# A change to a kernel

A Trainium2 kernel in raw Bass. Each change is traced through the code before it is run; then its result is given, and at the end why.

## The inputs

From the reference program:

~~~python
D_MODEL = 1024
BATCH = 1
SEQ = 256
DEPTH = 1
CTX_LEN = 256
GRID_W = 64
MIX_W = D_MODEL
F_W = MIX_W // 2
F_GROUPS = 4
F_GROUP_W = F_W // F_GROUPS
DN_W = MIX_W - F_W
DN_HEADS = 4
DK = DN_W // DN_HEADS
DV = DN_W // DN_HEADS
QK_W = DN_HEADS * DK
V_W = DN_HEADS * DV
CONV_CH = 2 * QK_W + V_W
W_IN = F_W + CONV_CH + V_W + 4 * DN_HEADS
CONV_K = 3
CHUNK = 64
N_GROUPS = 4
EXPERTS_PER_GROUP = 8
N_EXPERTS = N_GROUPS * EXPERTS_PER_GROUP
TOP_K = 2
D_EXPERT = D_MODEL // 2
MOE_BLOCK = 128
EPS = 1e-6
DEPTH_2 = 2
N_MEM = 256
ROPE_THETA = 500000.0
Q_BLOCK = 128
MLA_HEADS = 8
MLA_NOPE = 64
MLA_ROPE = 32
MLA_V = 64
MLA_Q_LORA = 384
MLA_KV_LORA = 256
SGU_GROUPS = 4
SGU_GROUP_DIM = 64
SGU_WIDTH = SGU_GROUPS * SGU_GROUP_DIM
SGU_CHUNK = 128
DIFF_HEADS = 4
DIFF_QK_DIM = 32
DIFF_V_DIM = 2 * DIFF_QK_DIM
DIFF_ROT = (2 * DIFF_QK_DIM) // 4 // 2
MIX_WIDTH = MLA_HEADS * MLA_V + SGU_WIDTH + DIFF_HEADS * DIFF_V_DIM
P_CQ = MLA_Q_LORA
P_CKV = MLA_KV_LORA
P_KR = MLA_ROPE
def setup_inputs(seed=0):
    out = dict(first_inputs(seed))
    for name, value in second_inputs(seed + 1).items():
        if name != "x":
            out[name + "_2"] = value
    return out
def setup_inputs(seed=0):
    import zlib
    import numpy as np
    out = dict(_drawn_inputs(seed))
    spreads = {}
    factors = {'c_ctx': 3.241,
     'b_mod': 3.002,
     'norm1_g': 4.751,
     'onorm_g': 5.153,
     'norm2_g': 4.104,
     'b_group': 34.559,
     'b_router': 6.402,
     'mla_cq_g_2': 8.0,
     'mla_ckv_g_2': 4.325,
     'diff_lam_k1_2': 3.22,
     'diff_lam_k2_2': 3.563,
     'ffn_conv_b_2': 5.746,
     'sgu_norm_g_2': 3.955,
     'sgu_b_s_2': 4.087,
     'diff_sub_g_2': 3.681}
    for name, (base, spread) in spreads.items():
        noise = np.random.default_rng([zlib.crc32(name.encode()), seed]).standard_normal(out[name].shape)
        drawn = base * np.exp(spread * noise) if base else spread * noise
        out[name] = jnp.asarray(drawn.astype(out[name].dtype))
    for name, factor in factors.items():
        out[name] = (out[name] * factor).astype(out[name].dtype)
    return out
~~~

## The kernel

This version passes the check below. Parts that the changes do not touch are left out, as marked.

~~~python
from contextlib import ExitStack
import concourse.bass as bass
from concourse import mybir
F32 = mybir.dt.float32
I32 = mybir.dt.int32
ALU = mybir.AluOpType
ACT = mybir.ActivationFunctionType
AX = mybir.AxisListType
P = 128
D = 1024
T = 256
TT = T // P
KC = D // P
# ... lines 14 to 19 left out
SLOT = 2048
SLOTS = 12
# ... lines 22 to 27 left out
LAYERS = 2
SLOTN = 64
PAIRS = NEXP // 2
# ... lines 31 to 38 stand in the diff
S_EXP = 6
PAIRED = [k for k in range(2, 1 + 6 * LAYERS) if k % 2 == 0 or k < 6 * LAYERS - 2]
C_FIRST = 2 * P + 16 + N_FREQ
S_PRE = S_MOD_A + S_IN + S_MOD_B + S_OUT
BASE = 4
# ... lines 44 to 48 left out
    at, out = 0, {}
# ... lines 50 to 63 left out
def constants():
    import numpy as np
    c = np.zeros((P, N_CST), np.float32)
    def put(name, a):
        o, n = CST[name]
        c[:, o:o + n] = np.asarray(a, np.float64).reshape(P, n)
# ... lines 70 to 84 left out
    put("invf", np.tile(np.concatenate([f1, f2]), (P, 1)))
    put("first4", np.tile(np.arange(4, 0, -1), (P, 1)))
    put("first8", np.tile(np.arange(8, 0, -1), (P, 1)))
    put("iota", np.tile(np.arange(SLOTN), (P, 1)))
    return c, np.ascontiguousarray(dft, np.float32)
def trunk_kernel(nc, stream, par_d, row_d, cst_d, dft_d, xc_d, mem_d, pos_d, sguw_d, out_d):
    ctx = ExitStack()
    with ctx:
        def sb(name, shape, dt=F32):
            return ctx.enter_context(nc.sbuf_tensor(name, shape, dt))
        def sem(name):
            return ctx.enter_context(nc.semaphore(name))
        ring = sb("ring", [P, SLOTS, SLOT])
        cst = sb("cst", [P, N_CST])
        par = sb("par", [P, N_PAR])
        row = sb("row", [P, N_ROW])
        xT = sb("xT", [P, KC, T])
        small = sb("small", [P, 1600])
# ... lines 103 to 108 stand in the diff
            for d in dims:
                n *= d
            v = t[:, at:at + n]
            if len(dims) == 2:
                v = v.rearrange("p (a b) -> p a b", a=dims[0])
            elif len(dims) == 3:
                v = v.rearrange("p (a b c) -> p a b c", a=dims[0], b=dims[1])
            return v
# ... lines 117 to 135 left out
        def bank(b, *dims):
            n = 1
            for d in dims:
                n *= d
            k = -(-n // 512)
            v = ps[:, b:b + k, :].rearrange("p a b -> p (a b)")[:, 0:n]
            if len(dims) == 2:
                v = v.rearrange("p (a b) -> p a b", a=dims[0])
            elif len(dims) == 3:
                v = v.rearrange("p (a b c) -> p a b c", a=dims[0], b=dims[1])
            return v
        def over(a, shape, axis=1):
            return a.unsqueeze(axis).to_broadcast(shape)
# ... lines 149 to 166 left out
        cvec, rst = S(36), S(TT)
# ... lines 168 to 174 left out
        r1v = S(7, TT)
# ... lines 176 to 182 left out
        def A(at, *dims):
            return view(arena, at, *dims)
# ... lines 185 to 234 left out
        sq = A(2048, KC, T)
# ... lines 236 to 267 left out
        memn, km = [view(ring[:, (BASE + LATE + n) % SLOTS, :], 0, KC, T) for n in range(2)]
        vm = view(ring[:, (BASE + LATE + 2) % SLOTS, :], 0, TT, D)
# ... lines 270 to 288 stand in the diff
        proj_ps, proj_ev = sem("proj_ps"), sem("proj_ev")
        conv_ok, act_ok = sem("conv_ok"), sem("act_ok")
        l2_sq, l2_ps = sem("l2_sq"), sem("l2_ps")
        gate_v, gate_a, gate_ps = sem("gate_v"), sem("gate_a"), sem("gate_ps")
# ... lines 293 to 299 left out
        vt_ok, ks_ps, r_ok, t2_ps, v2_ok, vc_ok, st_ps, s_ok = [
            sem("ch_" + n) for n in ("vtok", "ks", "r", "t", "v2", "v", "st", "s")]
# ... lines 302 to 308 stand in the diff
        y_ps, ylow_ok, tr_ps, yhigh_ok = sem("y_ps"), sem("ylow_ok"), sem("tr_ps"), sem("yhigh_ok")
        hidT_ok, selT_ok = sem("hidT_ok"), sem("selT_ok")
        selw_ps = sem("selw_ps")
        rank_dn = sem("rank_dn")
        full2 = [sem(f"slot_full_late{i}") for i in range(LATE)]
        late_ps, late_ev, memN_ok = sem("late_ps"), sem("late_ev"), sem("memN_ok")
        shB_ok, sh_ps = [sem("shift_" + n) for n in ("in", "ps")]
        xq_ok, xs_ps, xr_ok, xc_ok, hc_ok = [sem("norm_" + n) for n in ("sq", "sum", "root", "x", "h")]
        y_sum, yg_ok = sem("proj_y"), sem("proj_yg")
        xp_ok = sem("norm_pairs")
        cq_ok, cs_ps, cv_ok, sm_ok = sem("cv_sq"), sem("cv_sum"), sem("cv_ok"), sem("small_root")
        free2 = sem("slots_free_late")
# ... lines 321 to 323 left out
        sc_ps, max_ok, exp_ok, p_ok, pt_ps, pt_ev, o2_ps, o2_ev = [
            sem("at_" + n) for n in ("sc", "max", "exp", "p", "pt", "ptev", "o", "oev")]
# ... lines 326 to 331 stand in the diff
            return 12 * l + (u if u < 4 else 4 + (u - 4) // 2 if u < 12 else u - 4)
        def blocks(v):
            v = v.rearrange("p (c h m) -> p h c m", c=KC, h=2)
            return v[:, 0, 0:4], v[:, 0, 4:8], v[:, 1, 0:4], v[:, 1, 4:8]
        def products(b):
            return bank(b, 8, P)
        hs2 = A(6656, 4, 4, P)
        wq = [A(10752, 4, 4, P), A(2048, 4, 4, P)]
        def sums_at(l, part, n):
            return W_SUMS * l + SUMS_AT[part] + n
        def joins_at(l, part, n):
            return W_JOINS * l + JOINS_AT[part] + n
        def y_at(l, part, n):
            return Y_SUMS * l + Y_AT[part] + n
        def win_slot(l):
            return out_slot(l, 0) - 9 - (KV_HEADS[l] + 4) // 2
        def out_slot(l, k):
            return up_slot(l, 0) - (14, 4)[k] - (2 if l + 1 < LAYERS else 0)
        def up_slot(l, i):
            n = KV_START // 2
            for k in range(l + 1):
# ... lines 353 to 359 stand in the diff
        def _(sp):
            sp.dma_start(par[:, 0:N_FIRST], par_d[:, 0:N_FIRST]).then_inc(ld_first, 16)
            sp.dma_start(cst[:, 0:C_FIRST], cst_d[:, 0:C_FIRST]).then_inc(ld_first, 16)
            for n in (0, 1, 2, 3, 4, S_MOD_A, 5, 6, 7):
                sp.dma_start(ring[:, n, :], stream[n]).then_inc(full[n], 16)
            sp.dma_start(cst[:, C_FIRST:], cst_d[:, C_FIRST:]).then_inc(ld_cst, 16)
            sp.dma_start(row[:, :], row_d).then_inc(ld_cst, 16)
            sp.dma_start(ring[:, S_MOD_A + 1, :], stream[S_MOD_A + 1]).then_inc(full[S_MOD_A + 1], 16)
            sp.dma_start(par[:, N_FIRST:], par_d[:, N_FIRST:]).then_inc(ld_par, 16)
            for n in range(S_MOD_A + 2, SLOTS):
                sp.dma_start(ring[:, n, :], stream[n]).then_inc(full[n], 16)
            for n in range(SLOTS, S_PRE):
                sp.wait_ge(free, pre_slot(n) + 1 if n < SLOTS + BASE else n - BASE + 1)
                sp.dma_start(ring[:, pre_slot(n), :], stream[n]).then_inc(full[pre_slot(n)], 16)
            def moe_slot(j):
                return ring[:, (BASE + j) % SLOTS, :]
            for j in range(SLOTS):
                if j < SLOTS - BASE:
                    sp.wait_ge(o_ps, 2)
                else:
                    sp.wait_ge(free, S_PRE - SLOTS + j + 1)
                sp.dma_start(moe_slot(j), stream[S_PRE + j]).then_inc(full[(BASE + j) % SLOTS], 16)
            with sp.Fori(1, PAIRS) as i:
                for j in range(SLOTS):
                    sp.wait_ge(free, i * SLOTS + (S_PRE + j + 1 - SLOTS))
                    sp.dma_start(moe_slot(j), stream[i * SLOTS + (S_PRE + j)]).then_inc(full[(BASE + j) % SLOTS], 16)
            sp.wait_ge(rounds_ok, 1)
            rounds = sp.value_load(rounds_i[0:1, 0:1], min_val=1, max_val=T // SLOTN)
            with sp.If(rounds > 1):
                with sp.Fori(1, rounds) as r:
                    with sp.Fori(0, PAIRS) as i:
                        for j in range(SLOTS):
                            sp.wait_ge(free, r * S_MOE + i * SLOTS + (S_PRE + j + 1 - SLOTS))
                            sp.dma_start(moe_slot(j), stream[i * SLOTS + (S_PRE + j)]).then_inc(full[(BASE + j) % SLOTS], 16)
# ... lines 394 to 396 left out
            for j in range(LATE):
                sp.wait_ge(free, rounds * S_MOE + (S_PRE + j + 1 - SLOTS))
                sp.dma_start(late_slot(j), stream[S_PRE + S_MOE + j]).then_inc(full2[j], 16)
            with sp.Fori(0, n2 // LATE - 1) as r:
                for j in range(LATE):
                    sp.wait_ge(free2, r * LATE + (j + 1))
# ... lines 403 to 419 left out
        def _(pool):
            nc.gpsimd.memset(arena[:, 6144:12960], 0.0).then_inc(zeroed, 1)
            def tt(out, a, b, op=ALU.mult):
                return nc.gpsimd.tensor_tensor(out, a, b, op)
            steps = [0]
            def link(ins):
                steps[0] += 1
                ins.then_inc(pl_step, 1)
                pool.wait_ge(pl_step, steps[0])
# ... lines 429 to 432 left out
            pool.wait_ge(free, SLOTS)
            nc.gpsimd.memset(bB, 0.0)
            nc.gpsimd.memset(bF, 0.0).then_inc(fill_ok, 1)
            for k in range(4):
                pool.wait_ge(exp_ok2, 9 + k)
                tt(gQ[:, k], gQ[:, k], over(C(f"cum{k % 2}"), full_h)).then_inc(gq_ok, 1)
# ... lines 439 to 451 left out
            for s in range(1, 4):
                v = bF[:, 8 * s + 4:8 * s + 8, :]
                tt(v, v, over(beta[:, 1, s ^ 1, :], full_h, 2)).then_inc(fsp_ok, 1)
# ... lines 455 to 463 left out
            def pair_sums(k):
                for c in (2, 4):
                    pool.wait_ge(xq_ok, 8 * k + c + 2)
                    i = tt(sq[:, 0:2, :], sq[:, 0:2, :], sq[:, c:c + 2, :], ALU.add)
# ... lines 468 to 474 stand in the diff
                    mem_gain(memn, 1)
# ... lines 476 to 483 left out
            def link(ins):
                reached(mark(ins))
            return link, mark, reached
        def new_signal(eng):
            counts = {}
            def signal(ins, s, wait=True):
                counts[s.name] = counts.get(s.name, 0) + 1
                ins.then_inc(s, 1)
                if wait:
                    eng.wait_ge(s, counts[s.name])
                return counts[s.name]
            return signal
        @block.tensor
        def _(pe):
# ... lines 498 to 501 left out
            def mm(out, lhsT, rhs, start=True, stop=True, inc=None, tr=False, skip=False):
                if tr:
                    i = nc.tensor.transpose(out, lhsT, rhs)
                else:
                    i = nc.tensor.matmul(out, lhsT, rhs, start=start, stop=stop, skip_group_check=skip)
                if inc is not None:
                    i.then_inc(inc, 1)
                elif pend[0]:
                    i.then_inc(free2 if late[0] else free, pend[0])
                    pend[0] = 0
                return i
            def arrive():
                n = pos[0]
                pos[0] += 1
                if late[0]:
                    pe.wait_ge(full2[n % LATE], 16 * (n // LATE + 1))
                    return BASE + n % LATE
                pe.wait_ge(full[pre_slot(n)], 16 * pre_turn(n))
                return pre_slot(n)
            def release():
                pend[0] += 1
# ... lines 523 to 535 left out
            def job_b(s, src, t0, lo, n, tiles=1, kc=KC, width=None):
                b = job_bank()
                for t in range(tiles):
                    for c in range(kc):
                        last = c == kc - 1
# ... lines 541 to 956 left out
            def gather():
                for c in range(KC):
                    for t in range(TT):
                        mm(bank(0, KC, P)[:, c, :], h2tok[:, t, c * P:c * P + P],
                           sel[:, t].rearrange("p e n -> p (e n)"), t == 0, t == 1,
                           inc=g_ps if c % 4 == 3 and t else None)
# ... lines 963 to 969 left out
            with pe.Fori(0, rounds) as r:
                with pe.Fori(0, PAIRS // 2) as i:
                    for q in range(2):
# ... lines 973 to 977 left out
                        for j in range(4):
# ... lines 979 to 981 left out
                            for c in range(KC):
                                if j == 0 and c % 4 == 0:
                                    pe.wait_ge(hG_ok, at(2, 1 + c // 4))
                                for e in range(2):
                                    last = c == KC - 1
# ... lines 987 to 996 left out
                        for k in range(4):
                            mm(bank(0, 4, P)[:, k, :], hid[:, k * P:k * P + P], ident, tr=True,
                               inc=tr_ps if k == 3 else None)
                        pe.wait_ge(swt_ok, at(1, 1))
                        pe.wait_ge(hG_ok, at(2, 4))
                        for t in range(TT):
                            mm(bank(1, T)[:, t * P:t * P + P], selw[:, t].rearrange("p e n -> p (e n)"), ident, tr=True,
                               inc=selw_ps if t else None)
# ... lines 1005 to 1031 left out
            def late_a(s, half, mov, h_at=None, within=None):
                b = late_bank()
                for c in range(KC):
                    if within and c == 2:
                        within()
                    if h_at is not None:
                        pe.wait_ge(hc_ok, h_at + c + 1)
                    mm(bank(b, T), wA(s, c, half), mov[:, c, :], c == 0, c == KC - 1, late_ps if c == KC - 1 else None)
            def late_b(s, src, toks, lo, n, kc=KC, width=None, within=None):
                b = late_bank()
                for i, t in enumerate(toks):
                    for c in range(kc):
                        if within and c == 2:
                            within()
                        last = c == kc - 1
# ... lines 1047 to 1050 left out
            def mem_kv(l, n, src=memn, wait=None, within=None):
                for _ in range(n):
# ... lines 1053 to 1063 left out
                    if j % 2:
                        release()
            def sums(k):
                for c in (0, 1, 6, 7) if k in PAIRED else range(KC):
                    if k in PAIRED and c < 2:
                        pe.wait_ge(xp_ok, PAIRED.index(k) + 1)
# ... lines 1070 to 1076 stand in the diff
                        one, two = (mov, wt) if flip else (wt, mov)
                        mm(products(b)[:, r, :], one[:, c, :], two[:, c, :], c == 0, c == 3, inc if c == 3 else None)
                product(0, a11, src[:, 0:4, 0:P])
                product(1, a12, src[:, 4:8, 0:P])
                pe.wait_ge(wsum_ok, ready)
# ... lines 1082 to 1087 stand in the diff
                l, o = (k - 2) // 6, (k - 2) % 6 // 2
                assert pos[0] == out_slot(l, o)
                for n in range(4):
                    s = arrive()
                    if n in (1, 2):
                        seven((5, 2)[n - 1], s, src, hs, ws[n - 1], sums_at(l, ("mix", "mem")[o], n + 1), y_sum)
# ... lines 1094 to 1118 left out
            for l in range(LAYERS):
# ... lines 1120 to 1154 left out
                def turn(k):
# ... lines 1156 to 1158 left out
                    if k < 2:
                        for c in range(2):
                            for t in range(TT):
                                mm(bank(b, 2, T)[:, c, t * P:t * P + P],
                                   dt_[:, t, k * 256 + c * P:k * 256 + c * P + P], ident, tr=True,
                                   inc=tq_ps if c and t else None)
                    else:
                        src = qt if k < 6 else kc
                        for hh in range(2):
                            hd = 2 * ((k - 2) % 4) + hh
                            for t in range(TT):
                                mm(bank(b, 2, T)[0:MLA_D, hh, t * P:t * P + P],
                                   src[:, t, hd * MLA_D:hd * MLA_D + MLA_D], ident, tr=True,
                                   inc=tq_ps if hh and t else None)
# ... lines 1173 to 1239 left out
                for t in range(TT):
                    for g in range(4):
                        mm(bank(2, TT * 4, 64)[:, 4 * t + g, :], sguw[:, g, :], zt[:, t, 256 + 64 * g:256 + 64 * g + 64],
                           inc=mix_ps if t and g == 3 else None)
# ... lines 1244 to 1334 left out
                def up_first():
# ... lines 1336 to 1339 left out
                    for w in range(2):
                        s = arrive()
                        for half in range(2):
                            for c in range(KC):
                                last = c == KC - 1
                                if ahead and w + half == 0:
                                    pe.wait_ge(xq_ok, 8 * (n0 + 4) + c + 1)
                                elif half == 0 and w == int(ahead):
                                    pe.wait_ge(hc_ok, h0 + 16 + c + 1)
# ... lines 1349 to 1353 left out
                def up(i):
                    assert pos[0] == up_slot(l, i)
                    for w in range(2):
                        s = arrive()
                        n = joins_at(l, "ffn", 2 * (i - 1) + w)
                        if i > 1:
# ... lines 1360 to 1383 stand in the diff
                    sums(n0 + 5)
        @block.scalar
        def _(act):
# ... lines 1387 to 1390 left out
            signal = new_signal(act)
# ... lines 1392 to 1400 left out
            def squares(dst, src, after=None):
# ... lines 1402 to 1404 left out
                A_(dst, src, ACT.Square).then_inc(sq_ok, 1)
            def evac_squares(y):
                norms[0] += 1
                for j in range(KC):
                    b = take()
                    i = A_(sq[:, j, :], bank(b, T), ACT.Square)
                    if j == KC - 1:
                        i.then_inc(sq_ok, 1)
# ... lines 1413 to 1415 left out
            def norm_root(dst=rs[:, 0:T]):
                act.wait_ge(ss_ps, norms[0])
# ... lines 1418 to 1422 left out
            A_(sqA[:, :, 0:T], ctxT, ACT.Square).then_inc(sq_ok, 1)
# ... lines 1424 to 1611 left out
            A_(memsq, memN, ACT.Square).then_inc(mem_sq, 1)
# ... lines 1613 to 1637 left out
            for i, t in enumerate((1, 0)):
                act.wait_ge(o_ps, i + 1)
                A_(sqo[:, t], bank(t, H1, P), ACT.Square).then_inc(o_sq, 1)
# ... lines 1641 to 1644 left out
            for c in range(KC):
                act.wait_ge(proj_ev, 22 + c)
# ... lines 1647 to 1659 stand in the diff
                with act.Fori(0, PAIRS // 2) as i:
                    for q in range(2):
# ... lines 1662 to 1682 left out
            def x_squares(x_at, g=None):
                for c in range(KC):
                    act.wait_ge(xc_ok, x_at + c + 1)
                    if g is not None:
                        nc.scalar.mul(xg[:, c, :], xT[:, c, :], g[:, c:c + 1])
                    A_(sq[:, c, :], xT[:, c, :], ACT.Square).then_inc(xq_ok, 1)
            def x_root(k):
                act.wait_ge(xs_ps, k + 1)
# ... lines 1691 to 1703 stand in the diff
                    i.then_inc(yg_ok, 1)
            def gap(k, x_at, l):
                x_root(k)
                if l < LAYERS:
                    evac_kv(l, KV_GAP[0] + 1)
                x_squares(x_at, PR(f"ffn_pre{l - 1}") if l == LAYERS else None)
# ... lines 1710 to 1721 left out
            for l in range(LAYERS):
# ... lines 1723 to 1732 left out
                act.wait_ge(cb_ok, joins_at(l, "win", 1))
                A_(sq[:, 0:5, :], cv, ACT.Square).then_inc(cq_ok, 1)
# ... lines 1735 to 1845 left out
                for i in range(FFN_PAIRS):
                    f = FFN_PAIRS * l + i
                    q = i % 2
                    if i == 0:
# ... lines 1850 to 1855 stand in the diff
                            act.wait_ge(cb_ok, joins_at(l, "ffn", 2 * (i - 1) + k // 2 + 1))
                        a = A_(ca[:, q, k, :], cb[:, q, k, :] if i else bank(2 + k // 2, 2, T)[:, k % 2, :], ACT.Identity,
                               bias=PR(f"fbias{l}")[:, ch:ch + 1], scale=PR(f"fconv{l}", 3, 44)[:, 1, ch:ch + 1])
                    a.then_inc(tap_ok, 1)
                    act.wait_ge(conv2_ok, f + 1)
                    A_(ca[:, q, 0:2, :], ca[:, q, 0:2, :], ACT.Gelu_apprx_tanh).then_inc(gelu_ok, 1)
# ... lines 1862 to 1866 left out
            for n in range(2):
                act.wait_ge(xc_ok, 16 + 24 * LAYERS - 4 + 4 * n)
# ... lines 1869 to 1871 left out
        def _(dve):
            V = nc.vector
            link, mark, reached = new_step(dve, v_step)
            signal = new_signal(dve)
            MUL, ADD, SUB, MAX = ALU.mult, ALU.add, ALU.subtract, ALU.max
            def tt(out, a, b, op=MUL):
                return V.tensor_tensor(out, a, b, op)
# ... lines 1879 to 2115 left out
            for t in (1, 0):
                tt(otok[:, t], bank(t, H1, P), over(osum[:, t, :], full_h, 2)).then_inc(tok_ok, 1)
# ... lines 2118 to 2123 left out
            for c in range(KC):
# ... lines 2125 to 2144 left out
                if c > 1:
                    dve.wait_ge(sq_ok, c + 2)
                    i = tt(sq[:, 0, :], sq[:, 0, :], sq[:, c - 1, :], ADD)
                    if c < KC - 1:
                        link(i)
                    else:
# ... lines 2151 to 2157 stand in the diff
                i = stt(logits[:, t, :], bank(7, 76)[:, 4 + 36 * t:40 + 36 * t], rst[:, t:t + 1], cvec)
            link(i)
            def col(v, n):
                return over(v, [P, TT, n], 2)
# ... lines 2162 to 2171 left out
            first_max(r8b, m1, r8a, r8c, "first8", 8)
            link(stt(r8a, r8b, NEG, r8a))
            first_max(r8c, m2, r8a, r8c, "first8", 8)
            link(tt(r8a, r8b, r8c, ADD))
            for t in range(TT):
                i = tt(routed[:, t, :].rearrange("p (g e) -> p g e", g=4), over(r4b[:, t, :], [P, 4, 8], 2),
# ... lines 2178 to 2184 stand in the diff
            def pair(v, at):
                return v[:, :, at].unsqueeze(3).to_broadcast([P, TT, 2, SLOTN])
            iota = C("iota").unsqueeze(1).unsqueeze(1).to_broadcast([P, TT, 2, SLOTN])
            tt(sel, iota, pair(rank_next, slice(0, 2)), ALU.is_equal).then_inc(sel_ok, 1)
# ... lines 2189 to 2194 left out
            signal(V.tensor_copy(rounds_i[:, :], rounds_f[:, 0:1]), rounds_ok)
            def shifted(p, k):
                tt(hG[:, p, 4 * k:4 * k + 4, :], bank(k, 4, P),
                   over(mods[:, 3 * KC + 4 * k:3 * KC + 4 * k + 4, 0], [P, 4, P], 2), ADD).then_inc(hG_ok, 1)
# ... lines 2199 to 2205 stand in the diff
            link(V.reciprocal(w1, w1))
            link(tt(w2, w1, dd))
# ... lines 2208 to 2263 left out
            for l in range(LAYERS):
# ... lines 2265 to 2267 left out
                def token_sums(v, to=hs):
                    b11, b21, b12, b22 = v[:, 0:4, 0:P], v[:, 4:8, 0:P], v[:, 0:4, P:T], v[:, 4:8, P:T]
# ... lines 2270 to 2273 left out
                def weight_sums(n, to):
                    dve.wait_ge(full2[n % LATE], 16 * (n // LATE + 1))
                    a11, a12, a21, a22 = blocks(ring[:, (BASE + n % LATE) % SLOTS, :])
                    link(tt(to[:, 0], a21, a22, ADD))
                    tt(to[:, 2], a11, a21, SUB)
                    link(tt(to[:, 1], to[:, 0], a11, SUB))
                    tt(to[:, 3], a12, to[:, 1], SUB).then_inc(wsum_ok, 1)
                def halves(v):
                    return v.rearrange("p (a t) -> p a t", a=2)
                def join(b, low, high, w):
                    m = products(b)
                    two = [P, 2, P]
                    u = halves(ub[:, w])
                    link(V.tensor_copy(first_p[:, w], m[:, 0, :]))
                    link(tt(low, over(first_p[:, w], two), m[:, 1:3, :], ADD))
                    link(tt(u, over(low[:, 1], two), m[:, 5:7, :], ADD))
                    tt(low[:, 1], u[:, 0], m[:, 3, :], ADD)
                    tt(high, over(u[:, 1], two), m[:, 4:6, :], ADD).then_inc(cb_ok, 1)
# ... lines 2292 to 2314 left out
                def rotate(x1, x2, c, s, o1, o2, t, put=None):
# ... lines 2316 to 2319 left out
                    put = put or (lambda v: v)
# ... lines 2321 to 2417 left out
                def out_sums(v, o):
# ... lines 2419 to 2422 left out
                    for n in range(2):
                        dve.wait_ge(y_sum, y_at(l, ("mix", "mem")[o], n + 2))
# ... lines 2425 to 2430 left out
                dve.wait_ge(hc_ok, 24 * l + 16)
# ... lines 2432 to 2434 left out
                for u in range(12, 16):
                    if u < 14:
                        dve.wait_ge(y_sum, y_at(l, "q", u - 11))
# ... lines 2438 to 2444 left out
                if l + 1 == LAYERS:
                    dve.wait_ge(up_ps, (UP_SUMS + 1) * l + 1)
                    tt(bank(2, 2, T), bank(2, 2, T), over(rs[:, 0:T], [P, 2, T])).then_inc(hc_ok, 1)
                fw = PR(f"fconv{l}", 3, 44)
                def side_taps(i):
                    q = i % 2
                    dve.wait_ge(tap_ok, FFN_PAIRS * l + i + 1)
                    for side in range(2):
                        for k in range(4):
                            ch = 2 * i + k % 2 + 22 * (k // 2)
                            src = cb[:, q, k, :] if i else bank(2 + k // 2, 2, T)[:, k % 2, :]
                            dst = ca[:, q, k, 1:T] if side == 0 else ca[:, q, k, 0:T - 1]
                            src = src[:, 0:T - 1] if side == 0 else src[:, 1:T]
                            ins = stt(dst, src, fw[:, 2 * side, ch:ch + 1], dst)
# ... lines 2459 to 2483 stand in the diff
def tiles(w, n):
    k, m = w.shape
    return w.reshape(k // 128, 128, m // n, n).transpose(2, 1, 0, 3).reshape(m // n, 128, -1)
def kernel(**inputs):
    import numpy as np
    import concourse.bacc as bacc
# ... lines 2490 to 2492 left out
    at = [0]
    def put(t):
        stream[at[0]:at[0] + t.shape[0], :, :t.shape[2]] = t
        at[0] += t.shape[0]
# ... lines 2497 to 2506 left out
        put(np.stack([tiles(w, 512) for w in a["w_down"][0, pair]], 1).reshape(4, P, SLOT))
    put(tiles(a["mem_w_kv_2"][0], 256)[:KV_START // 2])
    for l in range(LAYERS):
# ... lines 2510 to 2513 left out
        win, kv = tiles(wp, 256), tiles(a["mem_w_kv_2"][l], 256)
# ... lines 2515 to 2520 left out
        put(tiles(a["mem_w_q_2"][l], 256))
        put(tiles(a["mem_w_o_2"][l], 256))
        if l + 1 < LAYERS:
            ahead = tiles(a["mem_w_kv_2"][l + 1], 256)
            put(ahead[:2])
        up, down = tiles(a["ffn_w_up_2"][l], 256), a["ffn_w_down_2"][l]
# ... lines 2527 to 2535 stand in the diff
    par = np.zeros((P, N_PAR), np.float32)
# ... lines 2537 to 2570 left out
    arrays = {
        "stream": stream, "par": par, "row": row, "cst": cst, "dft": dft,
        "xc": np.stack([chan(a["ctx"][0]), chan(a["x"][0])]),
        "mem": chan(a["mem_2"][0]),
# ... lines 2575 to 2581 stand in the diff
        args.append(nc.dram_tensor(k, v.shape, mybir.dt.from_np(v.dtype), kind="ExternalInput").ap())
    out = nc.dram_tensor("out_y", (P, KC, T), F32, kind="ExternalOutput").ap()
# ... lines 2584 to 2587 left out
~~~

## The check

Each version is built for the chip and then run in the instruction-level simulator with its race detector on. The run must end, and the outputs must be finite and agree with the reference within bounds. A version can fail by a data race, a semaphore race, a deadlock, NaN or inf, wrong values, a read of memory that it has not written, or a refusal by the build. The simulator fills memory that was never written with NaN and refuses most reads of bytes that still belong to an earlier tile.

## Change 1, to the kernel above

~~~diff
--- before.py
+++ after.py
@@ -31,8 +31,8 @@
 FFN_PAIRS = DFF // 256
 LATE = 9
 UP_SUMS = 2 * (FFN_PAIRS - 1)
-W_SUMS, SUMS_AT = UP_SUMS + 15, {"win": 0, "mix": 5, "q": 8, "mem": 11, "ffn": 14}
-W_JOINS, JOINS_AT = UP_SUMS + 10, {"win": 0, "mix": 4, "q": 6, "mem": 8, "ffn": 10}
+W_SUMS, SUMS_AT = UP_SUMS + 15 + FFN_PAIRS, {"win": 0, "mix": 5, "q": 8, "mem": 11, "ffn": 14}
+W_JOINS, JOINS_AT = UP_SUMS + 14, {"win": 0, "mix": 4, "q": 6, "mem": 8, "ffn": 10, "down": 10 + UP_SUMS}
 Y_SUMS, Y_AT = 18, {"win": 0, "mix": 4, "q": 8, "mem": 10, "ffn": 14}
 KV_START, KV_HEADS, KV_GAP = 4, (8, 4), (1, 2, 1)
 S_MOD_A, S_MOD_B, S_IN, S_OUT = 8, 16, 10, 4
@@ -103,6 +103,7 @@
         ipos = sb("ipos", [P, TT], I32)
         rounds_i = sb("rounds_i", [P, 1], I32)
         arena = sb("arena", [P, 21504])
+        extra = sb("extra", [P, 4096])
         ps = ctx.enter_context(nc.psum_tensor("ps", [P, 8, 512], F32))
         def view(t, at, *dims):
             n = 1
@@ -270,19 +271,24 @@
         qm = A(12800, KC, T)
         cat2, yb2 = A(8704, KC, T), A(6656, KC, T)
         ca = A(8704, 2, 4, T)
-        fT = A(10752, 2, 2, T)
+        f_all = [A(6656 + 512 * i, 2, T) for i in range(4)] + [A(10752 + 512 * i, 2, T) for i in range(2)] \
+            + [view(extra, 512 * i, 2, T) for i in range(5)]
+        f_sums = [view(extra, 2560 + 512 * i, 4, P) for i in range(3)]
         xg = A(8704, KC, T)
         warm = S(1)
         hs = A(11776, 4, 4, P)
         ws = [A(13824 + 2048 * w, 4, 4, P) for w in range(2)]
         cb = A(17920, 2, 4, T)
         ub, first_p = A(19968, 2, T), A(20480, 2, P)
+        wf = [ws[1], A(2048, 4, 4, P), ws[0]]
+        ffn_out = A(17920, KC, T)
+        down_bank = (0, 1, 2, 4, 5, 6, 7)
         ld_first, ld_par, ld_cst, ld_x, ld_mem, ld_dft, ld_sgu, out_done = [
             sem(n) for n in ("ld_first", "ld_par", "ld_cst", "ld_x", "ld_mem", "ld_dft", "ld_sgu", "out_done")]
         full = [sem(f"slot_full{i}") for i in range(SLOTS)]
         free = sem("slots_free")
         v_step, a_step, zeroed = sem("v_step"), sem("a_step"), sem("zeroed")
-        sq_ok, ss_ps, x_ok = sem("sq_ok"), sem("ss_ps"), sem("x_ok")
+        sq_ok, ss_ps = sem("sq_ok"), sem("ss_ps")
         root_ok = sem("root_ok")
         first_v, first_a, mod_ps, mods_ok = sem("first_v"), sem("first_a"), sem("mod_ps"), sem("mods_ok")
         modrow_ok, modt_ps = sem("modrow_ok"), sem("modt_ps")
@@ -302,7 +308,6 @@
         aq_ok, qe_ok = sem("q_aq"), sem("q_e")
         o_ps, o_sq, osum_ok, o_ok = [
             sem("o_" + n) for n in ("ps", "sq", "sum", "ok")]
-        rt_v, rt_a = sem("rt_v"), sem("rt_a")
         gu_ps, sg_ok, hid_ok, moe_ps = sem("gu_ps"), sem("sg_ok"), sem("hid_ok"), sem("moe_ps")
         tok_ps, rank_ps, zeros_ok, rounds_ok = sem("tok_ps"), sem("rank_ps"), sem("zeros_ok"), sem("rounds_ok")
         sel_ok, swt_ok, g_ps, hG_ok = sem("sel_ok"), sem("swt_ok"), sem("g_ps"), sem("hG_ok")
@@ -326,6 +331,7 @@
         ln_ok, mix_ps, ob_ok = sem("ln_ok"), sem("mix_ps"), sem("ob_ok")
         ot_ok = sem("ot_ok")
         memn_ok = sem("memn_ok")
+        dn_ps, third_ok = sem("ffn_down"), sem("ffn_third")
         up_ps, tap_ok, conv2_ok, gelu_ok, f_ok, wsum_ok, cb_ok = [
             sem("ffn_" + n) for n in ("up", "tap", "conv", "gelu", "f", "sums", "joined")]
         def outs_at(l, u):
@@ -353,7 +359,21 @@
                 n += 23 + (KV_HEADS[k] + 4) // 2 + (2 if k + 1 < LAYERS else 0)
                 if k < l:
                     n += 3 * FFN_PAIRS + 2
-            return n + (3 * i - 1 if i else 0)
+            return n + 2 * i
+        def ffn_slot(l, n):
+            return up_slot(l, 1) + n
+        def down_blocks(v):
+            v = v.rearrange("p (k h q m) -> p h k q m", k=2, h=2, q=4)
+            return v[:, 0, 0], v[:, 0, 1], v[:, 1, 0], v[:, 1, 1]
+        def ffn_blocks(l, n):
+            slot = ring[:, (BASE + ffn_slot(l, n) % LATE) % SLOTS, :]
+            return (blocks if n < UP_SUMS else down_blocks)(slot)
+        def up_done(l, n):
+            return (UP_SUMS + 1) * l + n + 2 + l // (LAYERS - 1)
+        def down_done(l, i):
+            return (FFN_PAIRS - 2) * l + i + 1
+        def third_at(l, n):
+            return (UP_SUMS + FFN_PAIRS) * l + n + 1
         turn_bank = (1, 3, 4, 1)
         block = ctx.enter_context(nc.Block())
         @block.sync
@@ -468,7 +488,33 @@
                     if c == 2:
                         link(i)
                 i.then_inc(xp_ok, 1)
+            def ffn(l):
+                def third(n):
+                    j = ffn_slot(l, n)
+                    pool.wait_ge(full2[j % LATE], 16 * (j // LATE + 1))
+                    if n == 0:
+                        pool.wait_ge(hc_ok, 24 * l + 24)
+                    elif 3 <= n < UP_SUMS + 3:
+                        pool.wait_ge(up_ps, up_done(l, n - 3))
+                    elif n >= UP_SUMS + 3:
+                        pool.wait_ge(dn_ps, down_done(l, n - UP_SUMS - 3))
+                    a11, a12, a21, a22 = ffn_blocks(l, n)
+                    tt(wf[n % 3][:, 2], a11, a21, ALU.subtract).then_inc(third_ok, 1)
+                for n in range(3):
+                    third(n)
+                for i in range(FFN_PAIRS):
+                    if i:
+                        third(2 * i + 1)
+                        third(2 * i + 2)
+                    f = FFN_PAIRS * l + i
+                    pool.wait_ge(gelu_ok, f + 1)
+                    pool.wait_ge(conv2_ok, f + 1)
+                    tt(f_all[i], ca[:, i % 2, 0:2, :], ca[:, i % 2, 2:4, :]).then_inc(f_ok, 1)
+                for n in range(UP_SUMS + 3, UP_SUMS + FFN_PAIRS):
+                    third(n)
             for k in PAIRED:
+                if k % 6 == 0:
+                    ffn(k // 6 - 1)
                 pair_sums(k)
                 if k == 3:
                     pool.wait_ge(late_ps, LATE_JOBS["kv_end0"])
@@ -1070,7 +1116,7 @@
                     else:
                         pe.wait_ge(xq_ok, 8 * k + c + 1)
                     mm(bank(3, T), ones, sq[:, c, :], c == 0, c == KC - 1, xs_ps if c == KC - 1 else None)
-            def seven(b, s, src, hsum, wsum, ready, done, flip=False):
+            def seven(b, s, src, hsum, wsum, ready, done, flip=False, third=None):
                 a11, a12, a21, a22 = blocks(ring[:, s % SLOTS, :])
                 def product(r, wt, mov, inc=None):
                     for c in range(4):
@@ -1082,6 +1128,8 @@
                 product(4, a22, hsum[:, 3])
                 product(5, wsum[:, 0], hsum[:, 0])
                 product(2, wsum[:, 1], hsum[:, 1])
+                if third is not None:
+                    pe.wait_ge(third_ok, third)
                 product(6, wsum[:, 2], hsum[:, 2])
                 product(3, wsum[:, 3], src[:, 4:8, P:T], done)
             def out_proj(k, src, chunk_ready):
@@ -1360,24 +1408,53 @@
                             pe.wait_ge(cb_ok, n - 1)
                         elif w:
                             pe.wait_ge(conv2_ok, FFN_PAIRS * l + 1)
-                        seven(2 * w, s, h, hs, ws[w], sums_at(l, "ffn", 2 * (i - 1) + w + 2), up_ps)
+                        at = 2 * (i - 1) + w
+                        seven(2 * w, s, h, hs, wf[at % 3], sums_at(l, "ffn", at + 2), up_ps, third=third_at(l, at))
                         release()
-                def down(i):
-                    f = FFN_PAIRS * l + i
-                    s = arrive()
-                    pe.wait_ge(f_ok, f + 1)
-                    for o in range(KC):
-                        for k in range(2):
-                            mm(bank(4 + o // 2, 2, T)[:, o % 2, :],
-                               ring[:, s % SLOTS, k * 1024 + o * P:k * 1024 + o * P + P], fT[:, i % 2, k, :],
-                               i == 0 and k == 0 and o % 2 == 0, False, skip=True,
-                               inc=y_sum if i == FFN_PAIRS - 1 and k and o % 2 else None)
-                    release()
+                def down(steps):
+                    slots = [arrive() for _ in steps]
+                    for i, s in zip(steps, slots):
+                        assert BASE + (ffn_slot(l, UP_SUMS + i)) % LATE == s
+                    tail = len(steps) > 1
+                    def product(i, s, r, p):
+                        at = UP_SUMS + i
+                        a11, a12, a21, a22 = down_blocks(ring[:, s % SLOTS, :])
+                        f, fs, w = f_all[i], f_sums[i % 3], wf[at % 3]
+                        wt, mov = {0: (a11, f[:, 0, 0:P]), 1: (a12, f[:, 1, 0:P]), 2: (w[:, 1], fs[:, 1]),
+                                   3: (w[:, 3], f[:, 1, P:T]), 4: (a22, fs[:, 3]), 5: (w[:, 0], fs[:, 0]),
+                                   6: (w[:, 2], fs[:, 2])}[r]
+                        last = r == 2 and (tail or p == 3)
+                        mm(ps[:, down_bank[r], p * P:p * P + P], wt[:, p, :], mov, i == 0 and p == 0, False, skip=True,
+                           inc=None if not last else dn_ps if not tail else y_sum if i == steps[-1] else None)
+                    def sums_ready(i):
+                        pe.wait_ge(wsum_ok, sums_at(l, "ffn", UP_SUMS + i + 2))
+                        pe.wait_ge(third_ok, third_at(l, UP_SUMS + i))
+                    for i in steps:
+                        pe.wait_ge(f_ok, FFN_PAIRS * l + i + 1)
+                    if tail:
+                        for i in steps:
+                            sums_ready(i)
+                        for p in range(4):
+                            for i, s in zip(steps, slots):
+                                for r in (0, 1, 4, 5, 6, 3, 2):
+                                    product(i, s, r, p)
+                    else:
+                        i, s = steps[0], slots[0]
+                        for r in (0, 1, 4, 5, 6, 3, 2):
+                            if r == 4:
+                                sums_ready(i)
+                            if r == 2 and i == 0:
+                                pe.wait_ge(cb_ok, joins_at(l, "ffn", UP_SUMS))
+                            for p in range(4):
+                                product(i, s, r, p)
+                    for _ in steps:
+                        release()
                 up_first()
-                for i in range(FFN_PAIRS):
-                    if i + 1 < FFN_PAIRS:
-                        up(i + 1)
-                    down(i)
+                for i in range(1, FFN_PAIRS):
+                    up(i)
+                for i in range(FFN_PAIRS - 2):
+                    down([i])
+                down([FFN_PAIRS - 2, FFN_PAIRS - 1])
                 if l + 1 < LAYERS:
                     gap(n0 + 5, l + 1)
                 else:
@@ -1647,13 +1724,13 @@
                 A_(sq[:, c, :], xT[:, c, :], ACT.Square).then_inc(sq_ok, 1)
             act.wait_ge(ss_ps, 2)
             root(rst, bank(7, TT), D).then_inc(root_ok, 1)
-            act.wait_ge(x_ok, 1)
+            act.wait_ge(gate_v, 4)
             for t in range(TT):
                 act.wait_ge(tok_ps, t + 1)
                 A_(h2tok[:, t, :], bank(3 + 2 * t, D), ACT.Copy, scale=rst[:, t:t + 1]).then_inc(norm_ok, 1)
-            act.wait_ge(rt_v, 1)
+            act.wait_ge(gate_v, 5)
             A_(r4a, r4a, ACT.Exp)
-            A_(r1v[:, 2], r1v[:, 2], ACT.Exp).then_inc(rt_a, 1)
+            A_(r1v[:, 2], r1v[:, 2], ACT.Exp).then_inc(gate_a, 1)
             act.wait_ge(rounds_ok, 1)
             rounds = act.value_load(rounds_i[0:1, 0:1], min_val=1, max_val=T // SLOTN)
             with act.Fori(0, rounds) as r:
@@ -1691,13 +1768,22 @@
                 root(rs[:, 0:T], bank(3, T), D).then_inc(xr_ok, 1)
             def y_squares(m, y, g):
                 A_(warm, C("ones")[:, 0:1], ACT.Sqrt)
+                if m % 3 == 2:
+                    for p in range(4):
+                        act.wait_ge(cb_ok, joins_at(m // 3, "down", p + 1))
+                        A_(sq[:, 2 * p:2 * p + 2, :], ffn_out.rearrange("p (h q) t -> p q h t", h=2)[:, p], ACT.Square)\
+                            .then_inc(xq_ok, 2)
+                        for c in (p, p + 4):
+                            i = nc.scalar.mul(y[:, c, :], ffn_out[:, c, :], g[:, c:c + 1])
+                        i.then_inc(yg_ok, 1)
+                    return
                 for n in range(4):
-                    joined = n in (1, 2) and m % 3 < 2
+                    joined = n in (1, 2)
                     out = cb[:, 0, 2 * n - 2:2 * n, :] if joined else bank(4 + n, 2, T)
                     if joined:
                         act.wait_ge(cb_ok, joins_at(m // 3, ("mix", "mem")[m % 3], n))
                     else:
-                        act.wait_ge(y_sum, y_at(m // 3, ("mix", "mem", "ffn")[m % 3], n + 1))
+                        act.wait_ge(y_sum, y_at(m // 3, ("mix", "mem")[m % 3], n + 1))
                     A_(sq[:, 2 * n:2 * n + 2, :], out, ACT.Square).then_inc(xq_ok, 2)
                     for c in (2 * n, 2 * n + 1):
                         i = nc.scalar.mul(y[:, c, :], out[:, c % 2, :], g[:, c:c + 1])
@@ -1850,6 +1936,8 @@
                         act.wait_ge(up_ps, (UP_SUMS + 1) * l + 1 + l // (LAYERS - 1))
                         if l + 1 == LAYERS:
                             act.wait_ge(hc_ok, 24 * LAYERS + 1)
+                    elif i > 1:
+                        act.wait_ge(f_ok, f - 1)
                     for k in range(4):
                         ch = 2 * i + k % 2 + 22 * (k // 2)
                         if i and k % 2 == 0:
@@ -2151,7 +2239,7 @@
                         i.then_inc(ha_ok, 1)
             dve.wait_ge(root_ok, roots[0] + 1)
             roots[0] += 1
-            signal(V.reciprocal(rst, rst), x_ok)
+            signal(V.reciprocal(rst, rst), gate_v)
             m, den, m1, m2, w1, w2, dd = r1v[:, 0], r1v[:, 1], r1v[:, 3], r1v[:, 4], r1v[:, 5], r1v[:, 6], r1v[:, 2]
             lg, le = logits[:, :, 0:4], logits[:, :, 4:36]
             for t in range(TT):
@@ -2178,7 +2266,7 @@
                        over(r8a[:, t, :], [P, 4, 8]))
             signal(i, zeros_ok)
             link(tt(r4a, lg, col(m, 4), SUB))
-            signal(tt(dd, m2, m1, SUB), rt_v)
+            signal(tt(dd, m2, m1, SUB), gate_v)
             dve.wait_ge(rank_ps, 1)
             link(tt(rank, bank(2, 96)[:, 0:64].rearrange("p (t e) -> p t e", t=TT), routed))
             link(ts(rank, rank, -1.0, ADD))
@@ -2199,7 +2287,7 @@
             for k in range(2):
                 dve.wait_ge(g_ps, 1 + k)
                 shifted(0, k)
-            dve.wait_ge(rt_a, 1)
+            dve.wait_ge(gate_a, 4)
             link(V.tensor_reduce(den, r4a, axis=AX.X, op=ADD))
             link(ts(w1, dd, 1.0, ADD))
             link(tt(w1, w1, den))
@@ -2459,25 +2547,47 @@
                         if side == 0:
                             link(ins)
                     signal(ins, conv2_ok, False)
+                def slot_sums(n):
+                    j = ffn_slot(l, n)
+                    if n >= UP_SUMS + 3:
+                        dve.wait_ge(dn_ps, down_done(l, n - UP_SUMS - 3))
+                    if n >= UP_SUMS:
+                        i = n - UP_SUMS
+                        dve.wait_ge(f_ok, FFN_PAIRS * l + i + 1)
+                        v, to = f_all[i], f_sums[i % 3]
+                        b11, b21, b12, b22 = v[:, 0, 0:P], v[:, 1, 0:P], v[:, 0, P:T], v[:, 1, P:T]
+                        link(tt(to[:, 0], b12, b11, SUB))
+                        tt(to[:, 2], b22, b12, SUB)
+                        link(tt(to[:, 1], b22, to[:, 0], SUB))
+                        tt(to[:, 3], b21, to[:, 1], SUB)
+                    dve.wait_ge(full2[j % LATE], 16 * (j // LATE + 1))
+                    a11, a12, a21, a22 = ffn_blocks(l, n)
+                    to = wf[n % 3]
+                    link(tt(to[:, 0], a21, a22, ADD))
+                    link(tt(to[:, 1], to[:, 0], a11, SUB))
+                    tt(to[:, 3], a12, to[:, 1], SUB).then_inc(wsum_ok, 1)
                 dve.wait_ge(hc_ok, 24 * l + 24)
                 token_sums(h)
-                for w in range(2):
-                    weight_sums(up_slot(l, 1) + w, ws[w])
+                for n in range(3):
+                    slot_sums(n)
                 for i in range(FFN_PAIRS):
-                    f = FFN_PAIRS * l + i
-                    more = 0 < i < FFN_PAIRS - 1
                     if i:
                         for w in range(2):
-                            dve.wait_ge(up_ps, (UP_SUMS + 1) * l + 2 * i + w + l // (LAYERS - 1))
+                            dve.wait_ge(up_ps, up_done(l, 2 * (i - 1) + w))
                             join(2 * w, halves(cb[:, i % 2, 2 * w, :]), halves(cb[:, i % 2, 2 * w + 1, :]), w)
-                    if more:
-                        weight_sums(up_slot(l, i + 1), ws[0])
+                            slot_sums(2 * i + 1 + w)
                     side_taps(i)
-                    if more:
-                        weight_sums(up_slot(l, i + 1) + 1, ws[1])
-                    dve.wait_ge(gelu_ok, f + 1)
-                    dve.wait_ge(conv2_ok, f + 1)
-                    tt(fT[:, i % 2], ca[:, i % 2, 0:2, :], ca[:, i % 2, 2:4, :]).then_inc(f_ok, 1)
+                for n in range(UP_SUMS + 3, UP_SUMS + FFN_PAIRS):
+                    slot_sums(n)
+                for p in range(4):
+                    dve.wait_ge(y_sum, y_at(l, "ffn", p + 1))
+                    at = slice(p * P, p * P + P)
+                    low, high, u = halves(ffn_out[:, p, :]), halves(ffn_out[:, p + 4, :]), halves(ub[:, p % 2])
+                    link(V.tensor_copy(first_p[:, p % 2], ps[:, down_bank[0], at]))
+                    link(tt(low, over(first_p[:, p % 2], [P, 2, P]), ps[:, down_bank[1]:down_bank[2] + 1, at], ADD))
+                    link(tt(u, over(low[:, 1], [P, 2, P]), ps[:, down_bank[5]:down_bank[6] + 1, at], ADD))
+                    tt(low[:, 1], u[:, 0], ps[:, down_bank[3], at], ADD)
+                    tt(high, over(u[:, 1], [P, 2, P]), ps[:, down_bank[4]:down_bank[5] + 1, at], ADD).then_inc(cb_ok, 1)
                 add_scaled(yb, n0 + 5, 3 * l + 2)
 def rows_of(v, k):
     return v.reshape(-1, k, 128).transpose(2, 0, 1).reshape(128, -1)
@@ -2527,9 +2637,7 @@
         down = down.reshape(FFN_PAIRS, 2, P, D).transpose(0, 2, 1, 3).reshape(FFN_PAIRS, P, 2 * D)
         for i in range(FFN_PAIRS):
             put(np.stack([up[i], up[FFN_PAIRS + i]]))
-            if i:
-                put(down[i - 1:i])
-        put(down[FFN_PAIRS - 1:])
+        put(down)
         if l + 1 < LAYERS:
             put(ahead[2:4])
     assert at[0] == S_ALL
@@ -2575,7 +2683,7 @@
         "pos": a["positions_2"].reshape(TT, P).T,
         "sguw": a["sgu_w_s_2"].transpose(0, 3, 1, 2),
     }
-    nc = bacc.Bacc("TRN2", target_bir_lowering=False, num_devices=1)
+    nc = bacc.Bacc("TRN2", target_bir_lowering=False, num_devices=1, dynamic_dma_scratch_size=1024)
     args = []
     arrays = {"in_" + k: np.ascontiguousarray(v) for k, v in arrays.items()}
     for k, v in arrays.items():
~~~

### Trace

1. Hunks in order.
   - Constants: W_SUMS adds FFN_PAIRS, W_JOINS becomes UP_SUMS + 14 with a "down" part.
   - `extra` [P, 4096] is new.
   - `fT` gives way to `f_all` (11 tiles), `f_sums`, `wf` (3 tiles), `ffn_out` and `down_bank`.
   - Semaphores: `x_ok`, `rt_v`, `rt_a` leave, their counts folded into `gate_v` and `gate_a`; `dn_ps`, `third_ok` arrive.
   - `up_slot` and slot helpers: the ups stand together, then the downs.
   - Pool: `ffn(l)` does the third weight sum and the gate product.
   - PE: `seven` gains `third`; `down` becomes seven products in banks 0,1,2,4,5,6,7.
   - Scalar: `y_squares` takes `ffn_out`; the tap loop waits `f_ok`.
   - Vector: `slot_sums`, final joins.
   - Host: `put(down)` in one piece; scratch size 1024.

2. Counts. `22 * (k // 2)` gives DFF = 2816, so FFN_PAIRS = 11 and UP_SUMS = 20. W_SUMS = 46: 14 before ffn, one token sum, 31 slots; 14 + 1 + 31 = 46. W_JOINS = 34: 10 + 20 + 4. `f_all` has 4 + 2 + 5 = 11 tiles. `extra` ends at 2560 + 3·512 = 4096. The stream has 2 up slots per pair, 22, then 11 downs: 33, matching 3·FFN_PAIRS. These agree.

3. Space. ring 98304 + xT 8192 + small 6400 + arena 86016 + extra 16384 = 215296 bytes, with cst, par and row of unprinted width. The scratch request falls from the usual 16 KiB to 1 KiB. The total cannot be formed; the deciding widths are left out.

4. Arena overlaps. `f_all[0..3]` covers 6656..8704, `ca` 8704..10752, `f_all[4,5]` 10752..11776, `hs` 11776..13824, `wf[2]` 13824..15872, `wf[0]` 15872..17920, `ffn_out` 17920..19968 (the `cb` bytes). `wf[1]` at 2048 is `sq`. Does a sum overwrite squares still being read? Pool and Vector wait `hc_ok, 24 * l + 24`; h depends on the root, which depends on xs_ps, the end of the PE's read of sq. At the tail, wf[1] serves n = 28 last, and `y_squares` writes sq after cb_ok, after y_sum, which follows down(8) on the PE. Matmuls complete in program order, by the Trainium skill's TensorE page. Closed.

5. `wf` reuse. Up sum n = 3 overwrites the tile of n = 0. Both writers wait `up_done(0, 0)` = 2, since up_first gives one count in layer 0; layer 1 gives 21 + 2 + 1 = 24, because there up_first gives two. Middle n = 13: up_done = 15, for n = 10. At n = 23 the wait is down_done(0, 0) = 1, for n = 20; last n = 30 waits 8, for i = 7. dn_ps has 9 counts per layer (i = 0..8, on r == 2, p == 3). `f_sums[i % 3]` shares that wait. Each holds.

6. Ring slots. Could the ring refill a slot while Pool or Vector still reads it? The PE waits both wsum_ok and third_ok before `release()`, and the count rides on a later matmul. Slot n needs n - 9 free, while the sums of n wait for n - 3 to be multiplied, so no cycle: n = 22 needs n = 13, done in up(7). The tail arrives at two slots at once, inside LATE = 9.

7. Gate product on Pool. It reads `ca` after gelu_ok and conv2_ok f + 1, all in SBUF, legal for Pool. Scalar reuses ca[q] at i after `f_ok, f - 1`, which is pair i - 2's product. Last i = 10 waits for 11l + 9, the ninth product, i = 8. Good.

8. PSUM banks at the change from up to down. `seven(2 * w, ...)` puts w = 0 in banks 0 and 1 (products 0..3 and 4..6), w = 1 in banks 2 and 3. Vector reads them in `join(2 * w, ...)` and then gives cb_ok.
   In up(i), the PE waits `cb_ok, n - 1`, with n = joins_at(2(i - 1) + w). For i = 2, w = 0 that is ffn count 1, the join of up(1) w = 0. For i = 10: w = 0 waits count 17, w = 1 waits count 18. The joins of up(10) itself are counts 19 (banks 0, 1) and 20 (banks 2, 3).

9. What does the PE wait for before it writes banks 0 and 1 again? After up(10) comes `down([0])`: `arrive()` on slot 20's load; `pe.wait_ge(f_ok, FFN_PAIRS * l + 1)`, met by Pool's first gate product; then r = 0 with p = 0..3 into `down_bank[0]` = 0, and r = 1 into bank 1. `sums_ready(i)` comes only at r == 4, and `if r == 2 and i == 0: pe.wait_ge(cb_ok, joins_at(l, "ffn", UP_SUMS))` only at the final product. The count-20 wait covers bank 2, but stands after r = 0 and r = 1 have been issued.

10. Does another chain bring count 19 to the PE earlier? In up(10) w = 1, wsum_ok is for slot 19, which Vector makes at i = 9, w = 0; third_ok for slot 19 is Pool's at i = 9; cb_ok is 18. Vector then still has slot_sums(20) and side_taps(9) before it waits for up(10) w = 0 and runs the count-19 join. Slot 20's load depends on the release of slot 11, far earlier. f_ok of pair 0 is older still. Even `sums_ready(0)` would be for slot 20, summed before that join. Nothing orders the join's reads of banks 0 and 1 before the down writes.

11. Consequence. While Vector reads `m[:, 0, :]` through `m[:, 4:6, :]`, the PE may write bank 0 columns 0..511 with start=True at p == 0, then bank 1. The Trainium skill's PSUM page says a TensorE write with a VectorE read in one bank and quadrant collides and that hardware does not arbitrate. The old down wrote banks 4..7, so it needed no such wait. Only w = 1's 28 matmuls separate them in time, and Vector has its own queue of work; that is no ordering.

12. Remaining places. The start flag is set once per bank (i == 0, p == 0), before the other columns: correct. Seven-product pairing: r = 3 uses w[:, 3] with f[:, 1, P:T], r = 4 uses a22 with fs[:, 3], as in `seven`. The final joins read bank pairs (1,2), (6,7), (5,6) and bank 4, matching m[1:3], m[5:7], m[4:6], m[3]; y_sum comes four times. In the tail, y_sum for p = 0 lets Vector read all seven banks while the PE writes p = 1 into other columns of the same banks: again a bank shared by two engines with no order between them. gate_v and gate_a counts depend on partly unprinted earlier signals; 4 and 5 follow each other in Vector's order.

13. Weighing. No cycle or bad value was found, and space remains open only through unprinted widths. The unordered reuse of banks 0 and 1 occurs in both layers on every build, and the tail's shared banks add a second overlap. The forecast is that the race detector reports a PSUM access conflict between the down products and the Vector joins.

Verdict before the run: it fails with a data race (chance of passing: 12 in 100).

### Result

The version failed with a data race.

~~~text
PsumBankConflict: PSUM bank conflict (core 0): PE WRITE(ps) and the earlier DVE READ(ps) both use PSUM bank 0, partitions 0-31, and nothing orders them: the earlier instruction is DVE instruction #1151 and engine PE is only synchronized with DVE instructions through #1132.
Prior Instruction I-10152 : DVE TensorTensor wait:S[v_step]>=497 out=[dt.float32@arena_set+18048:[[21504, 128], [1, 128]]] in=[dt.float32@arena_set+19968:[[21504, 128], [1, 128]], dt.float32@ps_set+384:[[4096, 128], [1, 128]]] op=AluOpType.add 
Current Instruction I-4449 :  PE Matmult wait:S[ffn_f]>=1 out=[dt.float32@ps_set:[[4096, 128], [1, 128]]] in=[dt.float32@arena_set+6656:[[21504, 128], [1, 128]], dt.float32@ring_set+10240:[[24576, 128], [1, 128]]] start_tensor_calc=True stop_tensor_calc=False tile_size=(128, 128) tile_position=(0, 0)  update:S[slots_free_late]++1
~~~

## Trying a fix

Steps 9 to 11 found it: Matmult I-4449, held only by `ffn_f`>=1, writes bank 0 against DVE #1151's unordered read at `ps_set+384`. PE needs join UP_SUMS - 1 first. Step 12's tail, and likely `gap`'s first writes, need whole-bank ordering too.

~~~diff
--- before.py
+++ after.py
@@ -1441,4 +1441,6 @@
                     else:
                         i, s = steps[0], slots[0]
+                        if i == 0:
+                            pe.wait_ge(cb_ok, joins_at(l, "ffn", UP_SUMS - 1))
                         for r in (0, 1, 4, 5, 6, 3, 2):
                             if r == 4:
@@ -1456,4 +1458,5 @@
                     down([i])
                 down([FFN_PAIRS - 2, FFN_PAIRS - 1])
+                pe.wait_ge(cb_ok, joins_at(l, "down", 4))
                 if l + 1 < LAYERS:
                     gap(n0 + 5, l + 1)
@@ -2581,5 +2584,5 @@
                     slot_sums(n)
                 for p in range(4):
-                    dve.wait_ge(y_sum, y_at(l, "ffn", p + 1))
+                    dve.wait_ge(y_sum, y_at(l, "ffn", 4))
                     at = slice(p * P, p * P + P)
                     low, high, u = halves(ffn_out[:, p, :]), halves(ffn_out[:, p + 4, :]), halves(ub[:, p % 2])
~~~

Join 19 now precedes the first down write, and the existing wait covers bank 2. Vector starts the final joins only after all four `y_sum` counts, and PE starts the next section only after them. No cycle appears: join 19 needs only finished up products, and the final joins need only issued matmuls. Counts stay unchanged. The risk is a second fault in left-out bank users or in layer 1, which the first stop hid. Chance of passing: 77 in 100.

The patched version passed the check.

The run confirms that the patched version satisfies the check; it was not run on a chip. The wait for join 19 cures the reported fault. I-4449 was not "held only by `ffn_f`>=1": `cb_ok` for join 18 stood earlier in PE order. The other two waits were not tested alone, and the one before `gap` guesses at left-out lines, so the run does not show that it is needed. The wait for all four `y_sum` counts orders the tail's writes before the final joins, which read the same seven banks.

## Why change 1 failed

Two engines that use one PSUM bank and quadrant must be ordered, whichever columns they touch. The rule is in the check's message and in the Trainium skill's PSUM page. Before the change, `down` wrote banks 4 to 7, apart from the banks 0 to 3 that the up joins read. After it, `down([0])` writes banks 0 and 1 with PE having waited only for join 18, while join 19 still reads those banks. The page reports errors and wrong data from such collisions on trn2, so a run on a chip could give wrong results too.

The trace in hindsight. Steps 9 and 10 decided it, and the message confirms bank 0. One number in step 5 is false: for n = 13 Pool waits `up_done(0, 10)` = 12, not 15, which is `up_done(0, 13)`. The reuse of `wf` it describes is still ordered, and the verdict does not rest on it.

The tail overlap of step 12 was never run by itself, since the first check stopped earlier and the patched version orders the tail by waiting for all four `y_sum` counts. Step 3 rested on unprinted widths, and the gate counts of step 12 on unprinted signals. The failing run settles that the build accepts the space. The patched version leaves both parts as they were and passes, which supports them in the simulator.

To carry over. When a change moves an accumulation into PSUM banks that another engine still drains, check that the last drain of each bank is ordered before the first write to that bank in the same quadrants. A wait that stands only before a later product comes too late for the earlier writes.
